# A change to a kernel

A Trainium2 kernel in Tile. Each change is traced through the code before it is run; then its result is given, and at the end why.

## The inputs

From the reference program:

~~~python
D_MODEL = 2048
BATCH = 1
SEQ = 256
DEPTH = 1
CHUNK = 64
Q_BLOCK = 128
ATT_HEADS = 4
ATT_HEAD_DIM = 128
ATT_V_DIM = 2 * ATT_HEAD_DIM
ATT_WIDTH = ATT_HEADS * ATT_V_DIM
ROPE_THETA = 10000.0
CONV_CH = D_MODEL - ATT_WIDTH
CONV_WIDTH = 31
QK_COLS = ATT_HEADS * 2 * ATT_HEAD_DIM
IN_COLS = 2 * QK_COLS + ATT_WIDTH + 2 * CONV_CH
MIX_WIDTH = ATT_WIDTH + CONV_CH
FFN_HIDDEN = int(math.ceil(8 * D_MODEL / 3 / 256) * 256)
EPS = 1e-6
LN_EPS = 1e-5
kernel_name = "hybrid_diffattn_conformerconv_block"
_drawn_inputs = setup_inputs
def setup_inputs(seed: int = 0) -> dict:
    key = jax.random.key(seed)
    ks = jax.random.split(key, 20)
    f32 = jnp.float32
    L = DEPTH
    d = ATT_HEAD_DIM
    nrm = lambda k, shape, s: jax.random.normal(k, shape, f32) * s
    return {
        "x": jax.random.normal(ks[0], (BATCH, SEQ, D_MODEL), f32),
        "norm1_g": 1.0 + nrm(ks[1], (L, D_MODEL), 0.02),
        "w_in": nrm(ks[2], (L, D_MODEL, IN_COLS), D_MODEL ** -0.5),
        "q_norm_g": 1.0 + nrm(ks[3], (L, d), 0.02),
        "k_norm_g": 1.0 + nrm(ks[4], (L, d), 0.02),
        "lambda_q1": nrm(ks[5], (L, d), 0.1),
        "lambda_k1": nrm(ks[6], (L, d), 0.1),
        "lambda_q2": nrm(ks[7], (L, d), 0.1),
        "lambda_k2": nrm(ks[8], (L, d), 0.1),
        "subln_g": 1.0 + nrm(ks[9], (L, ATT_V_DIM), 0.02),
        "conv_w": nrm(ks[10], (L, CONV_WIDTH, 1, CONV_CH), CONV_WIDTH ** -0.5),
        "conv_b": nrm(ks[11], (L, CONV_CH), 0.02),
        "conv_ln_g": 1.0 + nrm(ks[12], (L, CONV_CH), 0.02),
        "conv_ln_b": nrm(ks[13], (L, CONV_CH), 0.02),
        "w_out": nrm(ks[14], (L, MIX_WIDTH, D_MODEL), MIX_WIDTH ** -0.5),
        "norm2_g": 1.0 + nrm(ks[15], (L, D_MODEL), 0.02),
        "w_gate": nrm(ks[16], (L, D_MODEL, FFN_HIDDEN), D_MODEL ** -0.5),
        "w_up": nrm(ks[17], (L, D_MODEL, FFN_HIDDEN), D_MODEL ** -0.5),
        "w_down": nrm(ks[18], (L, FFN_HIDDEN, D_MODEL), FFN_HIDDEN ** -0.5),
    }
def setup_inputs(seed=0):
    import zlib
    import numpy as np
    out = dict(_drawn_inputs(seed))
    spreads = {}
    factors = {'norm1_g': 2.857,
     'q_norm_g': 5.88,
     'k_norm_g': 5.66,
     'lambda_k2': 3.823,
     'subln_g': 5.333,
     'conv_b': 3.369,
     'conv_ln_g': 6.362,
     'conv_ln_b': 7.004,
     'norm2_g': 4.373}
    for name, (base, spread) in spreads.items():
        noise = np.random.default_rng([zlib.crc32(name.encode()), seed]).standard_normal(out[name].shape)
        drawn = base * np.exp(spread * noise) if base else spread * noise
        out[name] = __import__('jax').numpy.asarray(drawn.astype(out[name].dtype))
    for name, factor in factors.items():
        out[name] = (out[name] * factor).astype(out[name].dtype)
    return out
~~~

## The kernel

This version passes the check below. Parts that the changes do not touch are left out, as marked.

~~~python
import bisect
import math
from collections import deque
from contextlib import ExitStack
import numpy as np
import concourse.bass as bass
import concourse.tile as tile
from concourse import mybir
from concourse.masks import make_identity
from concourse._compat import with_exitstack
F32 = mybir.dt.float32
F32R = mybir.dt.float32r
AF = mybir.ActivationFunctionType
ALU = mybir.AluOpType
AX = mybir.AxisListType
P = 128
D = 2048
S = 256
NM = S // P
CHUNK = 64
H = 4
DH = 128
E = 2 * DH
CC = 1024
NCT = CC // P
W = 31
FF = 5632
KD = D // P
N = 512
LINE = 128
EPS = 1e-6
LN_EPS = 1e-5
LAMBDA_INIT = 0.8 - 0.6 * math.exp(0.0)
THETA = 10000.0
MASKED = -3.0e38
ROWS = (("norm1_g", "g1", KD), ("norm2_g", "g2", KD), ("subln_g", "sg", 2),
        ("conv_b", "cb", NCT), ("conv_ln_g", "lg", NCT), ("conv_ln_b", "lb", NCT))
VECS = ("q_norm_g", "k_norm_g", "lambda_q1", "lambda_k1", "lambda_q2", "lambda_k2")
NR = sum(n for _, _, n in ROWS)
AT = {key: sum(n for _, _, n in ROWS[:i]) for i, (_, key, _) in enumerate(ROWS)}
NK = 2
WARM = (14, 5)
XPARTS = (range(0, 2), range(2, 4), range(4, 8), range(8, 12), range(12, 16))
CONV_BLOCKS = (1, 1, 2, 2, 2)
AHEAD = 2
RAW_BUFS = 4
AUX = 4
LAG = (3, 2, 6)
HL_BUFS = 4
KTILE_US = 1.30
TAP_US = 0.396
CHAIN_US = 0.127
LO_US = 0.568
FGROUPS = (4, 4, 3)
HK = KD // 2
NS = 4
REST = [k for k in range(KD) if k % HK >= NS]
TWOS = [tuple(REST[i : i + 2]) for i in range(0, len(REST), 2)]
ORDER = "sgGsgGsUUsUu"
FIRST = "gugusgsUsGsU"
Q1, Q6, Q7, Q5, Q2, Q4, Q3, QX = range(8)
PRODUCTS = ((Q6, 5, 1), (Q7, 6, 2), (Q5, 4, 3), (Q1, 0, 5), (Q2, 1, 6), (Q4, 2, 0), (Q3, 3, 4))
DOWN = (dict(pairs=((1, 0), (1, 1), (2, 0)), order="gsGgsGgsuUuUu"),
        dict(pairs=((4, 0), (4, 1), (5, 0)), order="gsGgsGgsuUuUu"),
        dict(pairs=((8, 0), (8, 1), (9, 0)), order="gsGsgsuUu"))
LOAD_AHEAD, DMA_AHEAD, SUMS_AHEAD, HI_AHEAD, LO_AHEAD = 9, 5, 5, 4, 3
BLOCKS = 2 * KD + 1
TO_TRANSPOSE = 5
def rope_constants():
    inv = np.float32(THETA) ** (-np.arange(0, DH, 2, dtype=np.float32) / np.float32(DH))
    ang = np.arange(S, dtype=np.float32)[:, None] * inv[None, :].astype(np.float32)
    c, s = np.cos(ang), np.sin(ang)
    return np.ascontiguousarray(
        np.stack([np.concatenate([c, c], -1), np.concatenate([-s, s], -1)], 1).astype(np.float32)
    )
@with_exitstack
def tile_block(
    ctx: ExitStack,
    tc: tile.TileContext,
    x, conv_w, gains, vecs, rope, wts, out, placed_at,
):
    nc = tc.nc
    PSUM = bass.MemoryType.PSUM
    act, dve, pool, pe, sp = nc.scalar, nc.vector, nc.gpsimd, nc.tensor, nc.sync
    const = ctx.enter_context(tc.tile_pool(name="const", bufs=1))
    wp = ctx.enter_context(tc.tile_pool(name="wp", bufs=4))
    early = ctx.enter_context(tc.tile_pool(name="early", bufs=2))
    prestack = ExitStack()
    pre = prestack.enter_context(tc.tile_pool(name="pre", bufs=2))
    once = prestack.enter_context(tc.tile_pool(name="once", bufs=1))
    small = prestack.enter_context(tc.tile_pool(name="small", bufs=4))
    acc_ps = ctx.enter_context(tc.tile_pool(name="acc", bufs=4, space=PSUM))
    aux_ps = ctx.enter_context(tc.tile_pool(name="aux", bufs=AUX, space=PSUM))
    h = [pre.tile([P, D], F32, tag=f"h{m}", name=f"h{m}", bufs=1) for m in range(NM)]
    rstd2 = [const.tile([P, 1], F32, tag=f"rstd2_{m}", name=f"rstd2_{m}") for m in range(NM)]
    ident = const.tile([P, P], F32, tag="ident", name="ident")
    make_identity(nc, ident)
    arena = [const.tile([P, BLOCKS, P], F32R, tag=f"l{x}", name=f"l{x}") for x in ("hi", "lo")]
    neghalf = once.tile([P, 8], F32, tag="neghalf", name="neghalf")
    pool.memset(neghalf, -0.5)
    def warm_up(n):
        warm = aux_ps.tile([P, N], F32, tag="aux", name="ps_warm")
        for _ in range(n):
            pe.transpose(warm[:, :P], ident, ident)
    warm_up(WARM[0])
    rows = pre.tile([NR, P], F32, tag="rows", name="rows", bufs=1)
    act.dma_start(out=rows, in_=gains)
    act.copy(small.tile([P, 8], F32, tag="rsq", name="first"), neghalf)
    cols = once.tile([P, NR], F32, tag="cols", name="cols")
    def gain_columns():
        ps = aux_ps.tile([P, N], F32, tag="aux", name="ps_cols")
        pe.transpose(ps[:, :NR], rows, ident[:NR, :NR])
        act.copy(cols, ps[:, :NR])
    def col(key, k):
        return cols[:, AT[key] + k : AT[key] + k + 1]
    cw = pre.tile([P, LINE * 2], F32, tag="cw", name="cw", bufs=1)[:, : NCT * W].rearrange("p (c w) -> p c w", c=NCT)
    gcs = {}
    neg_lam = once.tile([P, 1], F32, tag="neg_lam", name="neg_lam")
    cw_rows = [pre.tile([W, N], F32, tag="va", name="cw_rows") for _ in range(CC // N)]
    rt = pre.tile([P, NM, 2, DH], F32, tag="vb", name="rt")
    gb = pre.tile([P, 2, DH], F32, tag="att", name="gb", bufs=4)
    lamv = pre.tile([P, 4, DH], F32, tag="vc", name="lamv")
    def late_loads():
        flat = conv_w.rearrange("o w i c -> (o w i) c")
        for i in range(CC // N):
            sp.dma_start(out=cw_rows[i], in_=flat[:, i * N : (i + 1) * N])
        for t, v in ((gb, vecs[:2]), (lamv, vecs[2:])):
            sp.dma_start(out=t, in_=v.rearrange("(o v) d -> o v d", o=1).to_broadcast(list(t.shape)))
        sp.dma_start(out=rt, in_=rope.rearrange("(m p) c d -> p m c d", p=P))
    def late_constants():
        late_loads()
        yield from lag(4)
        pw = aux_ps.tile([P, N], F32, tag="aux", name="ps_cw")
        for ct in range(NCT):
            pe.transpose(pw[:, ct * W : (ct + 1) * W], cw_rows[ct * P // N][:, ct * P % N : ct * P % N + P], ident[:W, :W])
        act.copy(cw.rearrange("p c w -> p (c w)"), pw[:, : NCT * W])
        while not normed:
            yield
        yield from lag(16)
        act.mul(cols[:, AT["sg"] : AT["sg"] + 2], cols[:, AT["sg"] : AT["sg"] + 2], 1.0 - LAMBDA_INIT)
        act.mul(gb[:, 0, :], gb[:, 0, :], 1.0 / math.sqrt(DH))
        hd = DH // 2
        for i, key in enumerate("qk"):
            for m in range(NM):
                t = pre.tile([P, 2, DH], F32, tag=f"gcs{key}{m}", name=f"gcs{key}{m}", bufs=1)
# ... lines 146 to 149 left out
        lp = pre.tile([P, 2, DH], F32, tag="att", name="lp", bufs=4)
        for i in range(2):
            pool.tensor_tensor(lp[:, i, :], lamv[:, 2 * i, :], lamv[:, 2 * i + 1, :], ALU.mult)
        yield from lag(4)
        dve.tensor_reduce(ls, lp, AX.X, ALU.add)
    ls = once.tile([P, 2], F32, tag="ls", name="ls")
    def negative_lambda():
        le = once.tile([P, 2], F32, tag="le", name="le")
        act.activation(le, ls, AF.Exp)
        pool.tensor_tensor(neg_lam, le[:, 1:2], le[:, 0:1], ALU.subtract)
        pool.tensor_scalar(neg_lam, neg_lam, 1.0, -LAMBDA_INIT, ALU.mult, ALU.add)
    def rsqrt_mean(dst, ss, n, eps):
        k = dst.shape[-1]
        t = small.tile([P, 8], F32, tag="rsq", name="rsq")
        pool.tensor_scalar(t[:, :k], ss, 1.0 / n, eps, ALU.mult, ALU.add)
        pool.tensor_tensor(dst, t[:, :k], neghalf[:, :k], ALU.pow)
    slot = [0]
    halves = {}
    def lhs_pair(pfx, k):
        if k % 2 == 0:
            halves[pfx] = lhs_two(pfx, k)
        return tuple(t[:, k % 2, :] for t in halves[pfx])
    def lhs_two(pfx, k):
        at = slot[0] % (KD // 2) * 4
        slot[0] += 1
        return arena_two(at)
    def arena_two(at):
        return tuple(a[:, at : at + 4].rearrange("p (k m) c -> p k (m c)", k=2) for a in arena)
    def split_scaled(pair, src, scale):
        hi, lo = pair
        act.activation(hi, src, AF.Copy, scale=scale)
        dve.scalar_tensor_tensor(lo, src, scale, hi.bitcast(F32), ALU.mult, ALU.subtract)
    running = []
    def start(gen):
        running.append(gen)
    def resume():
        for g in list(running):
            if next(g, StopIteration) is StopIteration:
                running.remove(g)
    def lag(n):
        for _ in range(n):
            yield
    held = [0]
    def room(n, hold=0):
        while held[0] + n > AUX:
            yield
        held[0] += hold
# ... lines 197 to 199 left out
    def spend(us):
        credit[0] -= us
    def run_side():
        credit[0] = min(credit[0] + KTILE_US, KTILE_US)
        while side and credit[0] > 0:
            side_step()
    def side_step():
        two = side[:2]
        turn[0] += 1
        q = two[turn[0] % len(two)]
        spend(TAP_US if len(two) > 1 else TAP_US + CHAIN_US)
        q.popleft()()
        if not q:
            side.remove(q)
    chunks = []
    before = {}
    def block(w, cols, ks, xs, done=None, bkey=None, first=True, last=True, spare=False, cuts=()):
        ks = list(ks)
        cols = [(cols, N)] if isinstance(cols, int) else cols
        width = sum(n for _, n in cols)
        bkey = bkey if bkey is not None else ("b", len(chunks))
        i = 0
        cuts = list(cuts)
        while i < len(ks):
            part = ks[i : i + (cuts.pop(0) if cuts else NK * N // width)]
            i += len(part)
            chunks.append(dict(w=w, k0=part[0], nk=len(part), cols=cols, width=width, xs=xs, bkey=bkey,
                               first=part[0] == ks[0] and first, last=last and i == len(ks),
                               done=done if i == len(ks) else None, spare=spare, by_dma=False,
                               load=load_chunk, round=round_chunk,
                               split=split_chunk, multiply=multiply))
    next_weight = [0]
    def weights(parts):
        n = sum(w for _, _, _, w in parts)
        src = wts[next_weight[0] : next_weight[0] + P * n].rearrange("(p n) -> p n", n=n)
        placed_at.append((next_weight[0], n, parts))
        next_weight[0] += P * n
        return src
    def load_chunk(c):
        view = lambda t: t.rearrange("p (k n) -> p k n", n=c["width"])[:, : c["nk"]]
        c["view"] = view
        if c.get("spare_raw"):
            c["raw"] = view(early.tile([P, 4 * N], F32, tag="wb", name="raw")[:, : NK * N])
        else:
            c["raw"] = view(wp.tile([P, NK * N], F32, tag="raw", name="raw", bufs=RAW_BUFS))
        ks = c["ks"] if "ks" in c else range(c["k0"], c["k0"] + c["nk"])
        c["src"] = src = weights([(c["w"], k, col, n) for k in ks for col, n in c["cols"]])
        sp.dma_start(out=c["raw"].rearrange("p k n -> p (k n)"), in_=src)
    def round_chunk(c):
        c["hi"] = c["view"](wp.tile([P, NK * N], F32R, tag="whi", name="whi", bufs=HL_BUFS))
        act.copy(c["hi"], c["raw"])
        if c["by_dma"]:
            c["lo"] = c["view"](wp.tile([P, NK * N], F32R, tag="wlo", name="wlo", bufs=HL_BUFS))
            act.activation(c["lo"], c["raw"], AF.Copy, scale=-1.0)
            pool.dma_start(out=c["lo"].rearrange("p k n -> p (k n)"), in_=c["src"].bitcast(F32R), accum_op=ALU.add)
    def split_chunk(c):
        if not c["by_dma"]:
            c["lo"] = c["view"](wp.tile([P, NK * N], F32R, tag="wlo", name="wlo", bufs=HL_BUFS))
            dve.tensor_tensor(c["lo"], c["raw"], c["hi"].bitcast(F32), ALU.subtract)
            spend(LO_US * c["nk"] * c["width"] / N)
    def operand(xs, k):
        while (pair := xs(k)) is None:
            while side:
                side_step()
            resume()
        return pair
    accs = {}
    def multiply(c):
        hi, lo = c["hi"], c["lo"]
        key = c["bkey"]
        if c["first"]:
            if c["spare"]:
# ... lines 272 to 274 left out
                accs[key] = [aux_ps.tile([P, N], F32, tag="aux", name="acc") for _ in range(NM)]
            else:
                accs[key] = [acc_ps.tile([P, N], F32, tag="acc", name="acc") for _ in range(NM)]
# ... lines 278 to 280 left out
        def first_half(m, j):
            ms = slice(m * P, (m + 1) * P)
            xhi, xlo = operand(c["xs"], c["k0"] + j)
            pe.matmul(ps[m], xhi[:, ms], hi[:, j, :], start=c["first"] and j == 0, stop=False)
            pe.matmul(ps[m], xlo[:, ms], hi[:, j, :], start=False, stop=False)
        def second_half(m, j):
            ms = slice(m * P, (m + 1) * P)
            xhi, _ = operand(c["xs"], c["k0"] + j)
            pe.matmul(ps[m], xhi[:, ms], lo[:, j, :], start=False, stop=c["last"] and j == nk - 1)
        if c is chunks[-1]:
            for m in range(NM):
                for half in (first_half, second_half):
                    for j in range(nk):
                        half(m, j)
        else:
            for j in range(nk):
                for m in range(NM):
# ... lines 298 to 309 left out
    def earlier(at, i, n):
        k = bisect.bisect_left(at, i) - n
        return at[k] if k >= 0 else None
    def may_load(i):
        c = chunks[i]
        if "kind" not in c:
            return False
        if "sides" in c:
            o = earlier(pair_at, i, 2)
            return "hi" in forms and (o is None or o in parted)
        o = earlier(two_at, i, RAW_BUFS)
        return o is None or o in parted or (o in rounded and chunks[o]["by_dma"])
    def load_until(n, forced=False):
        while loaded[0] < min(n, len(chunks)):
            i = loaded[0]
            if not (forced or may_load(i)):
                return
            loaded[0] += 1
            if i in before:
                before[i]()
            chunks[i]["load"](chunks[i])
    def may_sum(i):
        o = earlier(pair_at, i, 1)
        return "sides" not in chunks[i] or (loaded[0] > i and (o is None or o in parted))
    def sums_of(i):
        c = chunks[i]
        if "sides" in c and "t" not in c:
            load_until(i + 1, True)
            o = earlier(pair_at, i, 1)
            if o is not None:
                part_of(o)
            pair_sums(c)
    def round_of(i):
        if i not in rounded:
            rounded.add(i)
            load_until(i + 1, True)
            sums_of(i)
            chunks[i]["round"](chunks[i])
    def part_of(i):
        if i not in parted:
            parted.add(i)
            round_of(i)
            chunks[i]["split"](chunks[i])
    def run_chunks():
        n = len(chunks)
        pair_at.extend(i for i, c in enumerate(chunks) if "sides" in c)
        two_at.extend(i for i, c in enumerate(chunks) if "kind" in c and "sides" not in c)
        at = dict(part=0, dma=0, sums=0, round=0)
        first = next(i for i, c in enumerate(chunks) if "kind" in c)
        def until(what, do, stop, only=lambda c: True, may=lambda i: True):
            while at[what] < min(n, stop) and may(at[what]):
                if only(chunks[at[what]]):
                    do(at[what])
                at[what] += 1
        for t in range(n):
            if t >= first - AHEAD:
# ... lines 366 to 369 left out
                load_until(t + 1 + LOAD_AHEAD)
            else:
                until("part", part_of, t + 1 + (1 if t < len(XPARTS) else AHEAD))
            part_of(t)
            chunks[t]["multiply"](chunks[t])
# ... lines 375 to 379 left out
    rstd1 = [once.tile([P, 1], F32, tag=f"rstd1_{m}", name=f"rstd1_{m}") for m in range(NM)]
    ss1 = [small.tile([P, D // N], F32, tag=f"ss1_{m}", name=f"ss1_{m}", bufs=1) for m in range(NM)]
    def square_sum(src, accum, **kw):
        junk = pre.tile([P, N], F32, tag="junk", name="junk", bufs=1)
        act.activation(junk[:, : src.shape[-1]], src, AF.Square, accum_out=accum, **kw)
    def x_load(ks):
        cs = slice(ks[0] * P, (ks[-1] + 1) * P)
        for m in range(NM):
            sp.dma_start(out=h[m][:, cs], in_=x[m * P : (m + 1) * P, cs])
    def x_part(ks):
        for k in ks:
            ps = aux_ps.tile([P, N], F32, tag="aux", name="ps_x")
            for m in range(NM):
                pe.transpose(ps[:, m * P : (m + 1) * P], h[m][:, k * P : (k + 1) * P], ident)
            xT[k] = lhs_pair("x", k)
            split_scaled(xT[k], ps[:, :S], col("g1", k))
    def x_rest():
# ... lines 397 to 405 left out
        for m in range(NM):
            ss = small.tile([P, 1], F32, tag="ss1", name="ss1")
# ... lines 408 to 412 left out
    NB = N // P
    HN = N // 2
    UP = NB * (S + W - 1)
    upad = [pre.tile([P, -(-UP // LINE) * LINE], F32, tag=f"upad{b}", name=f"upad{b}", bufs=1)[:, :UP].rearrange(
# ... lines 417 to 419 left out
    y = pre.tile([P, NCT, S], F32, tag="y", name="y", bufs=1)
    def glu_done(c0, nct, ps):
# ... lines 422 to 426 left out
        for m in range(NM):
            sig.append(pre.tile([P, HN], F32, tag="p1", name="sig"))
            act.activation(sig[m][:, :w], ps[m][:, :w], AF.Sigmoid, scale=rstd1[m])
        yield from lag(2)
        us = []
        for m in range(NM):
            u = pre.tile([P, HN], F32, tag="wt", name="u", bufs=4)
            dve.scalar_tensor_tensor(u[:, :w], ps[m][:, w:], rstd1[m], sig[m][:, :w], ALU.mult, ALU.mult)
            us.append(u)
        spend(0.25)
        yield from lag(3)
        yield from room(1)
        pt = aux_ps.tile([P, 2, S], F32, tag="aux", name="ps_u")
# ... lines 440 to 449 left out
    def tap(k, ct):
        src = upad[ct // NB][:, ct % NB, k : k + S]
        wk = cw[:, ct, k : k + 1]
        dve.scalar_tensor_tensor(y[:, ct, :], src, wk, y[:, ct, :], ALU.mult, ALU.add)
        if k == W - 1:
            tapped[ct // NB] += 1
            if tapped[ct // NB] == NB:
                start(conv_back(ct // NB))
    tapped = [0, 0]
    ytok = {}
    stats = [small.tile([P, 2, dve.BN_STATS_DIM], F32, tag=f"stats{m}", name=f"stats{m}", bufs=1) for m in range(NM)]
    mixc = {}
    mixa = {}
    def conv_back(b):
        pts = []
        yield from lag(3)
        yield from room(2, 2)
        for m in range(NM):
            pt = aux_ps.tile([P, N], F32, tag="aux", name="ps_y")
# ... lines 469 to 476 left out
        held[0] -= 2
        yield from lag(2)
        for m in range(NM):
            dve.bn_stats(stats[m][:, b, :], ytok[m, b])
        spend(0.3)
        if b == 0:
            return
        yield
        act.activation(small.tile([P, 8], F32, tag="rsq", name="first"), neghalf, AF.Silu)
        mv = small.tile([P, NM, 2], F32, tag="mv", name="mv")
        for m in range(NM):
            dve.bn_aggr(mv[:, m, :], stats[m].rearrange("p a b -> p (a b)"))
        lnr = small.tile([P, NM], F32, tag="lnr", name="lnr")
        rsqrt_mean(lnr, mv[:, :, 1], 1.0, LN_EPS)
        lnb = small.tile([P, NM], F32, tag="lnb", name="lnb")
        pool.tensor_tensor(lnb, mv[:, :, 0], lnr, ALU.mult)
        pool.tensor_scalar(lnb, lnb, -1.0, 0.0, ALU.mult, ALU.add)
        yield from lag(2)
        for b in range(2):
            for m in range(NM):
                act.activation(ytok[m, b], ytok[m, b], AF.Identity, bias=lnb[:, m : m + 1], scale=lnr[:, m : m + 1])
            yield
        for b in range(2):
            for t in range(NB // 2):
                yield from room(1)
                pt = aux_ps.tile([P, 2, S], F32, tag="aux", name="ps_ln")
# ... lines 503 to 506 left out
                for j in range(2):
                    ct = b * NB + 2 * t + j
                    z = pre.tile([P, S], F32, tag="p1", name="z")
                    act.activation(z, pt[:, j, :], AF.Silu, bias=col("lb", ct), scale=col("lg", ct))
                    hi = pre.tile([P, S], F32R, tag="mchi", name=f"mchi{ct}", bufs=NCT)
                    lo = pre.tile([P, S], F32R, tag="mclo", name=f"mclo{ct}", bufs=NCT)
# ... lines 513 to 517 left out
    v_sb = [pre.tile([P, H * E], F32, tag=f"v{m}", name=f"v{m}", bufs=1) for m in range(NM)]
    qkT = {key: pre.tile([P, 2 * H, S], F32, tag=f"{key}T", name=f"{key}T", bufs=1) for key in "qk"}
    def qk_done(key, b, ps):
# ... lines 521 to 524 left out
        if key == "q":
# ... lines 526 to 529 left out
            for hd in (2 * b, 2 * b + 1):
                start(attend_scores(hd))
                yield from lag(4)
    placed = set()
    def qk_rows(key, b, m, ps):
        G = N // DH
        spend(1.65)
        ss = small.tile([P, G], F32, tag="ssq", name="ssq")
        for j in range(G):
            square_sum(ps[:, j * DH : (j + 1) * DH], ss[:, j : j + 1], scale=rstd1[m])
        f = small.tile([P, G], F32, tag="fq", name="fq")
        rsqrt_mean(f, ss, DH, EPS)
        pool.tensor_scalar(f, f, rstd1[m], 0.0, ALU.mult, ALU.add)
        yield from lag(LAG[0])
        qn = pre.tile([P, G, DH], F32, tag="va", name="qn")
        for j in range(G):
            act.activation(qn[:, j, :], ps[:, j * DH : (j + 1) * DH], AF.Copy, scale=f[:, j : j + 1])
        yield from lag(LAG[1])
        t1 = pre.tile([P, G, DH], F32, tag="vb", name="t1")
        t2 = pre.tile([P, G, DH], F32, tag="vc", name="t2")
# ... lines 550 to 555 left out
        dve.tensor_tensor(t1, t1, t2, ALU.add)
        yield from lag(LAG[2])
        yield from room(1)
        pt = aux_ps.tile([P, G, P], F32, tag="aux", name="ps_qk")
# ... lines 560 to 564 left out
    def attend_scores(hd):
# ... lines 566 to 568 left out
        for m in range(NM):
            L = (m + 1) * P
            sc = aux_ps.tile([P, 2, S], F32, tag="aux", name="ps_s")
# ... lines 572 to 575 left out
            scs.append(sc)
        yield from lag(2)
        nmxs, prs, sms = [], [], []
        for m in range(NM):
            L = (m + 1) * P
            sc = scs[m]
            dve.memset(sc[:CHUNK, :, L - CHUNK : L], MASKED)
            nmx = small.tile([P, 2], F32, tag="nmx", name="nmx")
            dve.tensor_reduce(nmx, sc[:, :, :L], AX.X, ALU.max, negate=True)
            nmxs.append(nmx)
        spend(0.1)
        yield from lag(3)
        for m in range(NM):
            L = (m + 1) * P
            pr = pre.tile([P, 2, S], F32, tag="pr", name="pr", bufs=4)
            sm = small.tile([P, 2], F32, tag="sm", name="sm")
# ... lines 592 to 596 left out
        held[0] -= 2
        yield from lag(2)
        rs, a1s = [], []
        for m in range(NM):
            r = small.tile([P, 2], F32, tag="r", name="r")
            dve.reciprocal(r, sms[m])
            a1 = small.tile([P, 1], F32, tag="a1", name="a1")
# ... lines 604 to 606 left out
        spend(0.3)
        yield from lag(2)
        p1s = []
        for m in range(NM):
            L = (m + 1) * P
            p1 = pre.tile([P, S], F32, tag="p1", name="p1")
            act.activation(p1[:, :L], prs[m][:, 1, :L], AF.Copy, scale=a1s[m])
            p1s.append(p1)
        yield from lag(2)
        wts = []
        for m in range(NM):
            L = (m + 1) * P
            wt = pre.tile([P, S], F32, tag="wt", name="wt", bufs=4)
            dve.scalar_tensor_tensor(wt[:, :L], prs[m][:, 0, :L], rs[m][:, 0:1], p1s[m][:, :L], ALU.mult, ALU.add)
            wts.append(wt)
        spend(0.4)
        yield from lag(4)
        yield from room(1)
        pt = aux_ps.tile([P, 3, P], F32, tag="aux", name="ps_wt")
# ... lines 626 to 631 left out
    def v_done(b, ps):
        yield
        for m in range(NM):
            act.activation(v_sb[m][:, b * N : (b + 1) * N], ps[m], AF.Copy, scale=rstd1[m])
        yield
        for hd in (2 * b, 2 * b + 1):
            start(attend_values(hd))
            yield
    def attend_values(hd):
# ... lines 641 to 645 left out
        o = aux_ps.tile([P, NM, E], F32, tag="aux", name="ps_o")
        for m in range(NM):
            for k in range(m + 1):
                pe.matmul(o[:, m, :], wT[:, (0 if m == 0 else 1 + k), :], v_sb[k][:, hd * E : (hd + 1) * E],
                          start=k == 0, stop=k == m)
        yield
        ss = small.tile([P, NM], F32, tag="sso", name="sso")
        for m in range(NM):
            square_sum(o[:, m, :], ss[:, m : m + 1])
        r = small.tile([P, NM], F32, tag="ro", name="ro")
        rsqrt_mean(r, ss, E, EPS)
        yield from lag(2)
        for m in range(NM):
            at_ = pre.tile([P, E], F32, tag="att", name="att", bufs=4)
# ... lines 660 to 664 left out
        pt = aux_ps.tile([P, 2, S], F32, tag="aux", name="ps_at")
# ... lines 666 to 668 left out
        for e in range(2):
            mixa[2 * hd + e] = lhs_pair("a", 2 * hd + e) if hd >= 2 else tuple(
                pre.tile([P, S], F32R, tag=t, name=t, bufs=4) for t in ("mahi", "malo"))
# ... lines 672 to 675 left out
    ss2 = [once.tile([P, 4], F32, tag=f"ss2_{m}", name=f"ss2_{m}") for m in range(NM)]
    def out_done(n, ps):
# ... lines 678 to 685 left out
        for t in range(0, N // P, 2):
            k = n * (N // P) + t
            yield from room(1)
            pt = aux_ps.tile([P, 2, S], F32, tag="aux", name="ps_h")
            for i in range(2):
                for m in range(NM):
                    pe.transpose(pt[:, i, m * P : (m + 1) * P], h[m][:, (k + i) * P : (k + i + 1) * P], ident)
            if k % HK == 0:
                hn.append(early.tile([P, HK, S], F32, tag="wb", name="hn"))
            rows = hn[k // HK][:, k % HK : k % HK + 2, :]
            for i in range(2):
                act.activation(rows[:, i, :], pt[:, i, :], AF.Copy, scale=col("g2", k + i))
            hi, lo = lhs_two("h", k)
            act.copy(hi, rows)
            dve.tensor_tensor(lo, rows, hi.bitcast(F32), ALU.subtract)
            for i in range(2):
                hT[k + i] = (hi[:, i, :], lo[:, i, :])
            yield
        for m in range(NM):
            square_sum(h[m][:, cs], ss2[m][:, n : n + 1])
        if n == D // N - 1:
            yield
            for m in range(NM):
                ss = small.tile([P, 1], F32, tag="ssh", name="ssh")
                dve.tensor_reduce(ss, ss2[m], AX.X, ALU.add)
                rsqrt_mean(rstd2[m], ss, D, EPS)
            yield
            yield
            prestack.close()
            ffn["pool"] = fp = ctx.enter_context(tc.tile_pool(name="ffn", bufs=1))
            spare_lhs.extend(fp.tile([P, 2, 2, S], F32R, tag=f"a{x}", name=f"a{x}") for x in ("hi", "lo"))
            start(make_forms())
    ffn = {}
    actT = {}
    sil = {}
    def silu_done(ps):
        yield
        for m in range(NM):
            sil[m] = ffn["pool"].tile([P, N], F32, tag=f"sum{m}", name="sil")
            act.activation(sil[m], ps[m], AF.Silu, scale=rstd2[m])
    def up_done(j, ps):
        fp = ffn["pool"]
        yield
        aa = []
        for m in range(NM):
            a = fp.tile([P, N], F32, tag=f"sum{2 + m}", name="a")
            dve.scalar_tensor_tensor(a, ps[m], rstd2[m], sil[m], ALU.mult, ALU.mult)
            aa.append(a)
        yield
        yield from transposed(j, aa)
    def group_of(j):
        return next(g for g in range(len(FGROUPS)) if j < sum(FGROUPS[: g + 1]))
    def place(g):
        pairs = DOWN[g]["pairs"]
        at = 7 * len(pairs)
        fhi, flo = (a[:, :at].rearrange("p (f q) c -> p f q c", f=7) for a in arena)
        twos = [(j, t) for j in range(sum(FGROUPS[:g]), sum(FGROUPS[: g + 1])) for t in range(2) if (j, t) not in pairs]
        free = [arena_two(i) for i in range(at, BLOCKS - 3, 4)]
        free += [tuple(a[:, i] for a in spare_lhs) for i in range(2)]
        assert len(free) >= len(twos)
        down[g] = dict(forms=(fhi, flo), pairs=pairs, twos=twos, at=dict(zip(twos, free)), ready=set())
    down = {}
    spare_lhs = []
    def transposed(j, aa):
        g = group_of(j)
        if g not in down:
            place(g)
        d = down[g]
        for t in range(N // P // 2):
            pool_, tag = (aux_ps, "aux") if j else (acc_ps, "acc")
            pt = pool_.tile([P, 2, S], F32, tag=tag, name="ps_a")
            for i in range(2):
                for m in range(NM):
                    c = (2 * t + i) * P
                    pe.transpose(pt[:, i, m * P : (m + 1) * P], aa[m][:, c : c + P], ident)
            if (j, t) in d["pairs"]:
                yield from pair_forms(j, t, pt)
            else:
                hi, lo = d["at"][j, t]
                act.copy(hi, pt)
                yield from lag(2)
                dve.tensor_tensor(lo, pt, hi.bitcast(F32), ALU.subtract)
            d["ready"].add((j, t))
            yield from lag(2 if j else 1)
    def pair_forms(j, t, pt):
        fp = ffn["pool"]
        q = down[group_of(j)]["pairs"].index((j, t))
        fhi, flo = (f[:, :, q] for f in down[group_of(j)]["forms"])
        a = fp.tile([P, 2, NM, P], F32, tag="sum0", name="af")
        act.copy(a, pt)
        a11, a21, a12, a22 = a[:, 0, 0], a[:, 0, 1], a[:, 1, 0], a[:, 1, 1]
        act.copy(fhi[:, :2], a[:, :, 0])
        act.activation(fhi[:, 2], a22, AF.Copy, scale=-1.0)
        yield
        f = fp.tile([P, 4, P], F32, tag="sum2" if j else "sum1", name="fs")
        dve.scalar_tensor_tensor(f[:, 1], a21, -1.0, a22, ALU.mult, ALU.subtract)
        dve.scalar_tensor_tensor(f[:, 2], f[:, 1], -1.0, a11, ALU.mult, ALU.subtract)
        dve.tensor_tensor(f[:, 3], a11, a21, ALU.subtract)
        dve.tensor_tensor(f[:, 0], a12, f[:, 2], ALU.subtract)
        act.copy(fhi[:, 3:], f)
        yield
        dve.tensor_tensor(flo[:, :2], a[:, :, 0], fhi[:, :2].bitcast(F32), ALU.subtract)
        dve.scalar_tensor_tensor(flo[:, 2], a22, -1.0, fhi[:, 2].bitcast(F32), ALU.mult, ALU.subtract)
        yield
        dve.tensor_tensor(flo[:, 3:], f, fhi[:, 3:].bitcast(F32), ALU.subtract)
    forms = {}
    def make_forms():
        fp = ffn["pool"]
        rep = fp.tile([P, S], F32, tag="sum1", name="rep")
        for m in range(NM):
            act.activation(rep[:, m * P : (m + 1) * P], ident, AF.Identity, bias=rstd2[m], scale=0.0)
        yield
        ps = aux_ps.tile([P, N], F32, tag="aux", name="ps_r")
        for m in range(NM):
            pe.transpose(ps[:, m * P : (m + 1) * P], rep[:, m * P : (m + 1) * P], ident)
        yield
        rb = fp.tile([P, S], F32, tag="sum2", name="rb")
        act.copy(rb, ps[:, :S])
        yield
        for i in range(2):
            for k in range(0, HK, 4):
                t = hn[i][:, k : k + 4, :]
                dve.tensor_tensor(t, t, rb.unsqueeze(1).to_broadcast([P, 4, S]), ALU.mult)
                yield
        nr = HK - NS
        chi = fp.tile([P, 2 * nr, S], F32R, tag="chi", name="chi")
        clo = fp.tile([P, 2 * nr, S], F32R, tag="clo", name="clo")
        for i in range(2):
            act.copy(chi[:, i * nr : (i + 1) * nr], hn[i][:, NS:])
        yield
        for i in range(2):
            dve.tensor_tensor(clo[:, i * nr : (i + 1) * nr], hn[i][:, NS:],
                              chi[:, i * nr : (i + 1) * nr].bitcast(F32), ALU.subtract)
            yield
        forms.update(plain={k: (chi[:, i, :], clo[:, i, :]) for i, k in enumerate(REST)})
        a11, a21 = (hn[0][:, :NS, m * P : (m + 1) * P] for m in range(NM))
        a12, a22 = (hn[1][:, :NS, m * P : (m + 1) * P] for m in range(NM))
        fhi = fp.tile([P, 7, NS, P], F32R, tag="fhi", name="fhi")
        flo = fp.tile([P, 7, NS, P], F32R, tag="flo", name="flo")
        f = fp.tile([P, 7, NS, P], F32, tag="wh", name="sums", bufs=2)[:, :4]
        dve.scalar_tensor_tensor(f[:, 1], a21, -1.0, a22, ALU.mult, ALU.subtract)
        dve.scalar_tensor_tensor(f[:, 2], f[:, 1], -1.0, a11, ALU.mult, ALU.subtract)
        act.copy(fhi[:, 0], a11)
        act.copy(fhi[:, 1], a12)
        act.activation(fhi[:, 2], a22, AF.Copy, scale=-1.0)
        yield
# ... lines 832 to 842 left out
    def load_pair(c):
        c["b"] = early.tile([P, 4, N], F32, tag="wb", name="wb")
        src = weights([(w, k, col, N) for w, col in c["sides"] for k in c["ks"]])
        sp.dma_start(out=c["b"].rearrange("p k n -> p (k n)"), in_=src)
    def pair_sums(c):
        assert "hi" in forms
        b = c["b"]
        c["t"] = t = ffn["pool"].tile([P, 4, N], F32, tag="wt", name="wt")
        dve.tensor_tensor(t[:, 2:4], b[:, 1:3], b[:, 0:1].to_broadcast([P, 2, N]), ALU.subtract)
        dve.tensor_tensor(t[:, 1], b[:, 1], t[:, 3], ALU.add)
        dve.tensor_tensor(t[:, 0], t[:, 1], b[:, 3], ALU.subtract)
    def round_pair(c):
        c["hi"] = ffn["pool"].tile([P, 7, N], F32R, tag="wh", name="wh", bufs=2)
        act.copy(c["hi"][:, 4:], c["b"][:, 1:])
        act.copy(c["hi"][:, :4], c["t"])
    def split_pair(c):
        c["lo"] = ffn["pool"].tile([P, 7, N], F32R, tag="wl", name="wl", bufs=2)
        dve.tensor_tensor(c["lo"][:, 4:], c["b"][:, 1:], c["hi"][:, 4:].bitcast(F32), ALU.subtract)
        dve.tensor_tensor(c["lo"][:, :4], c["t"], c["hi"][:, :4].bitcast(F32), ALU.subtract)
    def sum_bank(c, i):
        sums = c["sums"]
        if i not in sums:
            tag, pool_ = ("acc", acc_ps) if i < 4 else ("aux", aux_ps)
            sums[i] = pool_.tile([P, N], F32, tag=tag, name=f"q{i}")
        return sums[i]
    def multiply_pair(c):
        while not c["ready"](c):
# ... lines 870 to 882 left out
    def multiply_two(c):
        while not c["ready"](c):
            resume()
        hi, lo, plain = c["hi"], c["lo"], c["plain"](c)
        qs = (Q3, QX) if c["kind"] == "u" else (Q2, Q4)
        def first_half(m, i):
            ms = slice(m * P, (m + 1) * P)
            ps = sum_bank(c, qs[m])
            pe.matmul(ps, plain[i][0][:, ms], hi[:, i, :], start=i == 0 and bool(c["first"].get(qs[m])), stop=False)
            pe.matmul(ps, plain[i][1][:, ms], hi[:, i, :], start=False, stop=False)
        def second_half(m, i):
            ms = slice(m * P, (m + 1) * P)
            pe.matmul(sum_bank(c, qs[m]), plain[i][0][:, ms], lo[:, i, :], start=False,
                      stop=i == 1 and bool(c["last"].get(qs[m])))
        if c is chunks[-1]:
            for m in range(NM):
# ... lines 899 to 901 left out
                if m == 0:
                    start(c["done"](c["sums"]))
                    resume()
            return
        for i in range(2):
            for m in range(NM):
                first_half(m, i)
        resume()
        for m in range(NM):
            for i in range(2):
                second_half(m, i)
        resume()
        if c["done"]:
            start(c["done"](c["sums"]))
    def fast_block(order, side_u, side_g, pairs, twos, **kw):
        units, sums = [], {}
        left = dict(s=list(pairs), g=list(twos), u=list(twos))
        for unit in order:
            kind = unit.lower()
            p, ks = left[kind].pop(0)
            c = dict(kind=kind, sums=sums, done=None, first={}, last={}, p=p, ks=ks, by_dma=unit.isupper(), **kw)
            if kind == "s":
                c.update(sides=(side_u, side_g), load=load_pair, round=round_pair, split=split_pair,
                         multiply=multiply_pair, uses=[q for q, _, _ in PRODUCTS])
            else:
                w, col = side_g if kind == "g" else side_u
                c.update(w=w, nk=2, width=N, cols=[(col, N)], load=load_chunk, round=round_chunk, split=split_chunk,
                         multiply=multiply_two, uses=(Q3, QX) if kind == "u" else (Q2, Q4))
            units.append(c)
        assert not any(left.values())
        for q in range(8):
            users = [c for c in units if q in c["uses"]]
            users[0]["first"][q] = users[-1]["last"][q] = True
        chunks.extend(units)
        return units
    def gate_up_block(j, order):
        units = fast_block(order, ("w_up", j * N), ("w_gate", j * N), [(k, (k, k + HK)) for k in range(NS)],
                           [(None, ks) for ks in TWOS], ready=lambda c: "hi" in forms,
                           forms=lambda: (forms["hi"], forms["lo"]),
                           plain=lambda c: [forms["plain"][k] for k in c["ks"]])
        [c for c in units if c["kind"] == "s"][-1]["done"] = products_done
        units[-1].update(done=lambda sums: block_done(j, sums), prompt=True)
    def down_block(g, n):
        last = g == len(FGROUPS) - 1 and n == D // N - 2
        ks = lambda jt: (jt[0] * (N // P) + 2 * jt[1], jt[0] * (N // P) + 2 * jt[1] + 1)
        pairs = DOWN[g]["pairs"]
        twos = [(j, t) for j in range(sum(FGROUPS[:g]), sum(FGROUPS[: g + 1])) for t in range(2) if (j, t) not in pairs]
        units = fast_block(DOWN[g]["order"], ("w_down", n * N), ("w_down", (n + 1) * N),
                           [(q, ks(jt)) for q, jt in enumerate(pairs)], [(jt, ks(jt)) for jt in twos],
                           ready=lambda c: g in down and (pairs[c["p"]] if c["kind"] == "s" else c["p"]) in down[g]["ready"],
                           forms=lambda: down[g]["forms"],
                           plain=lambda c: [tuple(t[:, i, :] for t in down[g]["at"][c["p"]]) for i in range(2)])
        s = [c for c in units if c["kind"] == "s"][-1]
        s["done"] = lambda sums: down_products(n, sums, last)
        units[-1].update(done=lambda sums: down_done(n, sums, last), prompt=True)
    halfway = {}
    def bank_sums(q):
        fp = ffn["pool"]
        w1, u2, u3, w4 = (fp.tile([P, N], F32, tag=f"sum{i}", name=f"sum{i}") for i in range(4))
        dve.tensor_copy(w1, q[Q1])
        dve.tensor_tensor(u2, q[Q6], w1, ALU.add)
        dve.tensor_tensor(u3, q[Q7], u2, ALU.add)
        dve.tensor_tensor(w4, q[Q5], u3, ALU.add)
        dve.tensor_tensor(u2, q[Q5], u2, ALU.add)
        dve.tensor_tensor(w1, q[Q2], w1, ALU.add)
        dve.tensor_tensor(u3, q[Q4], u3, ALU.add)
        halfway.update(g=(w1, u3), u=(u2, w4))
    def products_done(q):
        bank_sums(q)
        for t in halfway["g"]:
            act.activation(t, t, AF.Silu)
        yield
    def block_done(j, q):
        while "g" not in halfway:
            yield
        g, u = halfway.pop("g"), halfway.pop("u")
        for m, i in enumerate((Q3, QX)):
            dve.tensor_tensor(u[m], q[i], u[m], ALU.add)
        for m in range(NM):
            dve.tensor_tensor(u[m], u[m], g[m], ALU.mult)
        yield from lag(TO_TRANSPOSE)
        yield from transposed(j, u)
    def add_to_out(m, n, t):
        pool.dma_start(out=out[m * P : (m + 1) * P, n * N : (n + 1) * N], in_=t, accum_op=ALU.add)
    def down_products(n, q, last):
        so_far = None
        if last:
            so_far = ffn["pool"].tile([P, 4, N], F32, tag="wt", name="so_far")[:, :NM]
            pool.dma_start(out=so_far, in_=out[:, n * N : (n + 1) * N].rearrange("(m p) n -> p m n", p=P))
        bank_sums(q)
        for m in range(NM):
            add_to_out(m, n + 1, halfway["g"][m])
        yield
        if last:
            for m in range(NM):
                dve.tensor_tensor(halfway["u"][m], halfway["u"][m], so_far[:, m], ALU.add)
        halfway["added"] = True
    def down_done(n, q, last):
        while "added" not in halfway:
            yield
        halfway.pop("added")
        halfway.pop("g")
        u = halfway.pop("u")
        parts = 2 if last else 1
        w = N // parts
        for m, i in enumerate((Q3, QX)):
            for part in range(parts):
                ws = slice(part * w, (part + 1) * w)
                dve.tensor_tensor(u[m][:, ws], q[i][:, ws], u[m][:, ws], ALU.add)
                if last:
                    sp.dma_start(out=out[m * P : (m + 1) * P, n * N + part * w : n * N + (part + 1) * w], in_=u[m][:, ws])
            if last and m == 0:
                yield
        if not last:
            for m in range(NM):
                add_to_out(m, n, u[m])
    QC, KC, VC, AC, GC = 0, 1024, 2048, 3072, 4096
    fx, fh, fa = xT.get, hT.get, actT.get
    fm = lambda k: mixa.get(k) if k < 8 else mixc.get(k - 8)
    c0 = 0
    for nct in CONV_BLOCKS:
        block("w_in", [(GC + c0 * P, nct * P), (AC + c0 * P, nct * P)], range(KD), fx,
              lambda ps, c0=c0, nct=nct: glu_done(c0, nct, ps), cuts=[len(p) for p in XPARTS] if c0 == 0 else ())
        c0 += nct
    for b in range(2):
        block("w_in", KC + b * N, range(KD), fx, lambda ps, b=b: qk_done("k", b, ps))
# ... lines 1028 to 1030 left out
    for ks, first, last in ((range(0, 4), True, False), (range(4, 8), False, False), (range(8, 16), False, True)):
        for n in range(3):
            block("w_out", n * N, ks, fm, (lambda ps, n=n: out_done(n, ps)) if last else None,
                  bkey=("o", n), first=first, last=last, spare=n == 2)
    block("w_out", 3 * N, range(16), fm, lambda ps: out_done(3, ps))
    for i, c in enumerate(chunks[len(XPARTS) : -12]):
        c["spare_raw"] = i % 3 == 2
    j0 = 0
    for g, nb in enumerate(FGROUPS):
        for j in range(j0, j0 + nb):
            if j:
                gate_up_block(j, FIRST if j == 1 else ORDER)
                continue
            block("w_gate", j * N, range(KD), fh, silu_done)
# ... lines 1045 to 1049 left out
        before[c] = lambda part=part: x_load(part)
    before[0] = lambda: (x_load(XPARTS[0]), gain_columns(), x_part(XPARTS[0]), warm_up(WARM[1]), start(x_rest()))
    before[len(XPARTS)] = lambda: start(late_constants())
    run_chunks()
_FLAT = {"x": (S, D), "conv_w": (1, W, 1, CC)}
_WEIGHTS = {"w_in": (D, 5120), "w_out": (D, D), "w_gate": (D, FF), "w_up": (D, FF), "w_down": (FF, D)}
def kernel(**inputs):
# ... lines 1057 to 1063 left out
    given["rope"] = rope_constants()
    total = sum(a * b for a, b in _WEIGHTS.values())
    flat = np.empty(total, np.float32)
    given["wts"] = flat
    for name, a in given.items():
        a = np.ascontiguousarray(a)
        arrays[f"in_{name}_dram"] = a
        args.append(nc.dram_tensor(f"in_{name}_dram", a.shape, mybir.dt.from_np(a.dtype), kind="ExternalInput").ap())
    args.append(nc.dram_tensor("out_0_dram", (S, D), F32, kind="ExternalOutput").ap())
# ... lines 1073 to 1075 left out
    ws = {name: np.asarray(inputs[name], dtype=np.float32).reshape(shape) for name, shape in _WEIGHTS.items()}
    assert sum(P * n for _, n, _ in placed_at) == total
    for o, n, parts in placed_at:
        tiles = [ws[w][k * P : (k + 1) * P, col : col + c] for w, k, col, c in parts]
        flat[o : o + P * n] = np.concatenate(tiles, axis=1).ravel()
    r = _run(nc, [arrays], core_ids=[0])
    return np.asarray(r.results[0]["out_0_dram"]).reshape(1, S, D)
~~~

## The check

Each version is built for the chip and then run in the instruction-level simulator with its race detector on. The run must end, and the outputs must be finite and agree with the reference within bounds. A version can fail by a data race, a semaphore race, a deadlock, NaN or inf, wrong values, a read of memory that it has not written, or a refusal by the build. The simulator fills memory that was never written with NaN and refuses most reads of bytes that still belong to an earlier tile. Tile gives a tile its slot at its first write; tiles of one tag take their slots in the order in which the code first writes them, while other ready work may be reordered; a deadlock over slots is found when the kernel is built. The race detector takes semaphore waits and drains, with what follows from them, as order. Queue order serves between TensorE's matmuls and transposes, except in the row-tile case below; on another engine it does not order a compute instruction's write after an earlier compute instruction's read, whatever the distance. It also counts as data races, when nothing orders them, two engines on one PSUM bank and 32-partition quadrant, reads included; two matmuls from different row tiles of one tiling mode into one bank and quadrant; and two Pool instructions in which different Q7 cores both read or both write the same 16 partitions, the cores being counted from each operand's start partition. A wait on an engine's compute instruction covers its earlier compute instructions. Most reads of SBUF or PSUM bytes last written under another tensor's name are refused, padding included.

## Change 1, to the kernel above

~~~diff
--- before.py
+++ after.py
@@ -60,9 +60,9 @@
 FIRST = "gugusgsUsGsU"
 Q1, Q6, Q7, Q5, Q2, Q4, Q3, QX = range(8)
 PRODUCTS = ((Q6, 5, 1), (Q7, 6, 2), (Q5, 4, 3), (Q1, 0, 5), (Q2, 1, 6), (Q4, 2, 0), (Q3, 3, 4))
-DOWN = (dict(pairs=((1, 0), (1, 1), (2, 0)), order="gsGgsGgsuUuUu"),
-        dict(pairs=((4, 0), (4, 1), (5, 0)), order="gsGgsGgsuUuUu"),
-        dict(pairs=((8, 0), (8, 1), (9, 0)), order="gsGsgsuUu"))
+DOWN = (dict(pairs=((1, 0), (1, 1), (2, 0)), order=("gsGgsGgsuUuUu",) * 2),
+        dict(pairs=((4, 0), (4, 1), (5, 0)), order=("gsGgsGgsuUuUu",) * 2),
+        dict(pairs=((8, 0), (8, 1), (9, 0)), order=("gsusGgsUu", "sgusGgsUu")))
 LOAD_AHEAD, DMA_AHEAD, SUMS_AHEAD, HI_AHEAD, LO_AHEAD = 9, 5, 5, 4, 3
 BLOCKS = 2 * KD + 1
 TO_TRANSPOSE = 5
@@ -763,7 +763,7 @@
             else:
                 hi, lo = d["at"][j, t]
                 act.copy(hi, pt)
-                yield from lag(2)
+                yield from lag(3 if j else 2)
                 dve.tensor_tensor(lo, pt, hi.bitcast(F32), ALU.subtract)
             d["ready"].add((j, t))
             yield from lag(2 if j else 1)
@@ -776,14 +776,14 @@
         a11, a21, a12, a22 = a[:, 0, 0], a[:, 0, 1], a[:, 1, 0], a[:, 1, 1]
         act.copy(fhi[:, :2], a[:, :, 0])
         act.activation(fhi[:, 2], a22, AF.Copy, scale=-1.0)
-        yield
+        yield from lag(2)
         f = fp.tile([P, 4, P], F32, tag="sum2" if j else "sum1", name="fs")
         dve.scalar_tensor_tensor(f[:, 1], a21, -1.0, a22, ALU.mult, ALU.subtract)
         dve.scalar_tensor_tensor(f[:, 2], f[:, 1], -1.0, a11, ALU.mult, ALU.subtract)
         dve.tensor_tensor(f[:, 3], a11, a21, ALU.subtract)
         dve.tensor_tensor(f[:, 0], a12, f[:, 2], ALU.subtract)
         act.copy(fhi[:, 3:], f)
-        yield
+        yield from lag(2)
         dve.tensor_tensor(flo[:, :2], a[:, :, 0], fhi[:, :2].bitcast(F32), ALU.subtract)
         dve.scalar_tensor_tensor(flo[:, 2], a22, -1.0, fhi[:, 2].bitcast(F32), ALU.mult, ALU.subtract)
         yield
@@ -946,7 +946,7 @@
         ks = lambda jt: (jt[0] * (N // P) + 2 * jt[1], jt[0] * (N // P) + 2 * jt[1] + 1)
         pairs = DOWN[g]["pairs"]
         twos = [(j, t) for j in range(sum(FGROUPS[:g]), sum(FGROUPS[: g + 1])) for t in range(2) if (j, t) not in pairs]
-        units = fast_block(DOWN[g]["order"], ("w_down", n * N), ("w_down", (n + 1) * N),
+        units = fast_block(DOWN[g]["order"][n // 2], ("w_down", n * N), ("w_down", (n + 1) * N),
                            [(q, ks(jt)) for q, jt in enumerate(pairs)], [(jt, ks(jt)) for jt in twos],
                            ready=lambda c: g in down and (pairs[c["p"]] if c["kind"] == "s" else c["p"]) in down[g]["ready"],
                            forms=lambda: down[g]["forms"],
~~~

### Trace

1. The diff, hunk by hunk.
 - `DOWN`: `order` becomes a tuple of two strings. Groups 0 and 1 repeat the old string. Group 2 changes from `gsGsgsuUu` to `gsusGgsUu` and `sgusGgsUu`. This touches the order in which `sum_bank` tiles (tags `acc`, `aux`), `raw`, `whi`, `wlo`, `wb`, `wt`, `wh` and `wl` are first written, and the weight stream.
 - `transposed`: one more yield between `act.copy(hi, pt)` and the `lo` subtract when `j` is nonzero. This touches the life of an `aux` tile.
 - `pair_forms`: two single yields become `lag(2)`. This touches `sum0` (`af`), `sum2` (`fs`), `fhi` and `flo`.
 - `down_block`: the string is picked by `n // 2`.

2. Do the strings index and count correctly? `down_block` works on columns `n` and `n + 1`, and `last` is tested at `n == D // N - 2`, which is 2. With n of 0 and 2 the index is 0 and 1. Group 2 has j = 8, 9, 10, so six (j, t), minus three pairs, leaves twos (9,1), (10,0), (10,1). `gsusGgsUu` holds 3 g/G, 3 s and 3 u/U; `sgusGgsUu` holds the same. `assert not any(left.values())` holds and no pop meets an empty list.

3. Does the weight stream still match? `weights` records each load in `placed_at`, and the host fills `flat` from those records. Units and bytes per block are unchanged, so the total assert still holds.

4. Are the accumulation flags right? `fast_block` sets `first` and `last` from the new unit list.
 - Order 0: Q2 and Q4 start at unit 0 (g) and stop at unit 6 (s). Q3 starts at unit 1 (s) and QX at unit 2 (u); both stop at unit 8.
 - Order 1: Q2, Q4 and Q3 start at unit 0 (s), QX at unit 2.
 - Each bank has one start; each sum is its own one-bank tile. By the Trainium skill's PSUM page a first matmul clears the written bits of its whole bank and quadrants, so two groups open there at once may not both start; here each bank holds one.
 - `multiply_pair`'s matmuls are left out, but `ORDER` already begins with s and `FIRST` already has u before s.

5. Is `bank_sums` still late enough? It reads Q1, Q6, Q7, Q5, Q2 and Q4, and is attached to the last s, unit 6. The g units are 0, 4, 5 and 1, 4, 5, all earlier. Q3 and QX are read only by `down_done`, attached to unit 8. No partial sum is read early.

6. Is the shorter tail after the last s safe? Formerly u, U, u followed it; now U, u. `down_done` holds at `while "added" not in halfway: yield`, and `down_products` sets that on its second resume. For the last block, `so_far` takes tag `wt` after the last pair's sums, and its DMA and add are Tile dependencies. Fewer units there change only time.

7. Weight buffers: do the new windows overrun `whi`/`wlo` (`HL_BUFS` 4)? DMA units may be rounded 5 ahead, others fewer. Over six units, `usGgsU` has four twos, `GgsUus` has four, and the seam `ugsusG` has four. The unchanged `gsuUuU` has five, so the new strings are no denser. The pair buffers keep the gates in `may_load` and `may_sum`. Part of the scheduling lines in `run_chunks` is left out.

8. Longer `pair_forms`: can `af` on `sum0` collide with the next `bank_sums`? Take j = 8, both halves pairs. From `block_done`, five yields, then the first half starts at resume 6, writes `fs` at 8, and ends at 11. The second half starts at 13, writes `fs` at 15, and ends at 18. The next `bank_sums` follows unit 9 of `ORDER`. With two resumes per unit that is past 20. The multiply_two lines print two resumes; multiply_pair's count is left out, and a larger one only moves `bank_sums` later. The sum tiles stay in a workable order.

9. Now `aux`, four banks. Question: do the two `ps_a` tiles of j = 10 still get banks in the first down block of group 2?
 - In the old order Q2, Q4 and Q3 hold three banks until the last s, and QX comes afterwards, so one bank was always spare.
 - In order 0, QX is first written in unit 2. From then Q2, Q4, Q3 and QX hold all four.
 - Units 4 and 5 use (10,0) and (10,1), which come from those `ps_a` tiles. Q2 and Q4 are freed only after the last s, unit 6, whose sums follow units 4 and 5. A `ps_a` first written after QX would therefore close a cycle over slots.

10. Count the trips. Units 0 and 1 precede QX's first write. `block_done` for j = 10 yields five times. `ps_a` for t = 0 is written at resume 6; with `lag(3)` the subtract is at 9; after `lag(2)`, t = 1 is written at resume 11 and is ready at 14. Unit 0 gives two resumes. The rest must come from unit 1, whose `multiply_pair` body of 13 lines is left out, and from the left-out end of the `run_chunks` loop, where `prompt` is probably used. If unit 1 resumes after each of its seven products in both halves, both tiles precede QX. If it resumes only twice, the cycle is real. The printed lines do not settle this.

11. Second down block, order 1: no transposes of j = 10 remain, because unit 5 of the block before cannot run until (10,1) is ready. QX early is harmless there. In groups 0 and 1 the u units still follow the last s.

12. Races and values: the hunks add no instruction, only move traced ones. `lo`, `flo` and `fs` keep their operands and engines, and `ready.add` still follows the subtract. `hi` at (j, t) goes to its own place. No unwritten read appears.

13. Weighing. Flags, sums, counts and buffers close on printed lines. The riskiest access is QX's first write in unit 2 ahead of the j = 10 transposes; its cycle needs few resumes in the unseen `multiply_pair`, and no printed line forces it. A deadlock at the build is the one serious alternative. The forecast is a pass, with moderate confidence.

Verdict before the run: it passes the check (chance of passing: 62 in 100).

### Result

The version deadlocked.

~~~text
DeadlockException: Deadlock detected!
Tile ps_a_8543 (needed by I-8544, InstMatmult from kernel.py::760) is waiting for a slot of tag 'aux' of pool 'aux' (bufs=4); all of that tag's slots are held by q4_8446, q5_8449, q6_8496, q7_8514.
Tile raw_8584 (needed by I-8585, InstDMACopy from kernel.py::247) is waiting for a slot of tag 'raw' (without tag= or offset=, a tile's tag is its name) of pool 'wp' (bufs=4); all of that tag's slots are held by raw_8423, raw_8466, raw_8510, raw_8564.
If the tiles on a line above must be live at the same time, raise bufs= for their tag or give some of them another tag.
  line 1074, in kernel: with tile.TileContext(nc) as tc, tc.manual_schedule():
~~~

## Trying a fix

Steps 9 and 10 found this cycle: `q4_8446`, `q5_8449`, `q6_8496` and `q7_8514` hold `aux` while `ps_a_8543` waits. The first group-2 string's early u is at fault. Moving that u behind the third g, still before the last s, makes `ready` place both transposes first.

~~~diff
--- before.py
+++ after.py
@@ -63,5 +63,5 @@
 DOWN = (dict(pairs=((1, 0), (1, 1), (2, 0)), order=("gsGgsGgsuUuUu",) * 2),
         dict(pairs=((4, 0), (4, 1), (5, 0)), order=("gsGgsGgsuUuUu",) * 2),
-        dict(pairs=((8, 0), (8, 1), (9, 0)), order=("gsusGgsUu", "sgusGgsUu")))
+        dict(pairs=((8, 0), (8, 1), (9, 0)), order=("gsGsgusUu", "sgusGgsUu")))
 LOAD_AHEAD, DMA_AHEAD, SUMS_AHEAD, HI_AHEAD, LO_AHEAD = 9, 5, 5, 4, 3
 BLOCKS = 2 * KD + 1
~~~

The third g uses (10, 1), and its `ready` loop resumes the generator until both `ps_a` tiles are traced, so `q7` comes afterwards and no cycle remains. The counts stay three of each kind, and no six-unit window inside the new string holds more than four twos. The remaining risk is a second fault behind the first, in the untouched second string or the longer `pair_forms`; that weighs less than the cure. Chance of passing: 82 in 100.

The patched version passed the check.

The pass supports that the first group-2 string's u at unit 2 was the fault: the only edit was to that string, moving the u behind the third g and the `G` ahead of the second s, and the patched version was not run on a chip. It cures the fault for the check, and gives up the u between the first two pairs while keeping the two-unit tail. Making that u's `ready` wait for both halves of j = 10 would be another place. The lags were not tested alone.

## Why change 1 failed

The rule that decides comes from the message and the stated slot rule: tiles of one tag take slots in code order, so a `ps_a` traced after the fourth accumulator can only wait for a release. Q2 and Q4 are released only after the last s, and their sums first need the operands that the transposes of j = 10 make, which closes the cycle. The message does not say which of the two `ps_a` tiles of j = 10 waits, and `multiply_pair`'s resumes are in left-out lines. With `AUX = 4` the old group-2 string was protected by keeping every u after the last s, which left one bank for the transposes. The `raw` line is likely a consequence.

On a chip. The build stops while the instructions are being ordered, so no program exists and nothing reaches a chip.

The trace in hindsight. Step 9 had the cycle. Step 10 counted that t = 1 is first written at resume 11 and that unit 0 gives two, so nine more had to fall before QX; it then called the matter unsettled, and step 13 read that as a pass: "no printed line forces it". Step 8 had taken two resumes per unit, as `multiply_two` prints, which leaves even t = 0 at resume 6 short.

Printed evidence went unused. `pool_, tag = (aux_ps, "aux") if j else (acc_ps, "acc")` gives only j = 0 another pool, and the block after it, `FIRST`, has u at unit 1. That points to transposes and an early QX not fitting in `aux` together. The patched version shows that a u may stand before the last s: in the first group-2 string it follows the third g, and in the second it still stands ahead of the third g, where no transposes of j = 10 remain, as step 11 said.

Step 13's "needs few resumes" understates step 10's own count, by which any number below nine more closes the cycle. Step 7 checked `whi` and `wlo` but not `raw`; that line is likely secondary. The flag and stream counts in steps 2 to 5 hold.

To carry over. When a reorder opens an accumulator bank earlier, count the tag's slots held from that write to their release, and check that every tile needed before the release is first written before the last slot goes. A count that leaves most of the needed trips to one unseen unit speaks for the deadlock.
